# A change to a kernel

A Trainium2 kernel in raw Bass. Each change is traced through the code before it is run; then its result is given, and at the end why.

## The inputs

From the reference program:

~~~python
D_MODEL = 1024
BATCH = 1
SEQ = 128
DEPTH = 1
DEC_BATCH = 1
DEC_SEQ = 256
PAST_LEN = 128
GRID_W = 64
N_HEADS_A = 8
HEAD_DIM_A = 64
D_ATT = N_HEADS_A * HEAD_DIM_A
KH_MAX = 8
KW = 16
Q_BLOCK = 128
D_RNN = 512
N_RG_BLOCKS = 8
RG_BLOCK = D_RNN // N_RG_BLOCKS
CONV_W = 4
CONV_PAD = (2, 1)
RG_C = 8.0
N_EXPERTS = 64
TOP_K = 8
N_GROUPS = 8
TOPK_GROUP = 4
D_EXPERT = 256
D_SHARED = 256
ROUTED_SCALE = 2.5
N_MOD = 6
EPS = 1e-6
NEG = -1e30
D_IN = 3 * D_ATT + 2 * D_RNN + 2 * D_MODEL
SPLITS = (D_ATT, 2 * D_ATT, 3 * D_ATT, 3 * D_ATT + D_RNN, 3 * D_ATT + 2 * D_RNN, 3 * D_ATT + 2 * D_RNN + D_MODEL)
kernel_name = "hybrid_natten_rglru_moe_diffusion_step"
~~~

The reference program's inputs, by name, type and shape:

~~~text
x_prompt: float32 [1, 128, 1024]
x_sample: float32 [1, 256, 1024]
cache_k: float32 [1, 1, 128, 8, 64]
cache_v: float32 [1, 1, 128, 8, 64]
state_h_fwd: float32 [1, 1, 512]
state_h_bwd: float32 [1, 1, 512]
c: float32 [1, 1024]
c_ctx: float32 [1024]
norm1_g: float32 [1, 1024]
norm2_g: float32 [1, 1024]
final_g: float32 [1024]
w_ada: float32 [1, 1024, 6144]
b_ada: float32 [1, 6144]
w_in: float32 [1, 1024, 4608]
rpb: float32 [1, 8, 15, 31]
conv_w: float32 [1, 4, 512]
conv_b: float32 [1, 512]
rg_wa: float32 [1, 2, 8, 64, 64]
rg_ba: float32 [1, 2, 512]
rg_wx: float32 [1, 2, 8, 64, 64]
rg_bx: float32 [1, 2, 512]
rg_lam: float32 [1, 2, 512]
w_pa: float32 [1, 512, 1024]
w_pb: float32 [1, 512, 1024]
w_out: float32 [1, 1024, 1024]
w_router: float32 [1, 1024, 64]
b_router: float32 [1, 64]
w_gate_e: float32 [1, 64, 1024, 256]
w_up_e: float32 [1, 64, 1024, 256]
w_down_e: float32 [1, 64, 256, 1024]
w_gate_s: float32 [1, 1024, 256]
w_up_s: float32 [1, 1024, 256]
w_down_s: float32 [1, 256, 1024]
~~~

## The kernel

This version passes the check below. Parts that the changes do not touch are left out, as marked.

~~~python
from contextlib import ExitStack
import concourse.bass as bass
from concourse import mybir
# ... lines 4 to 9 stand in the diff
P = 128
D = 1024
KD = D // P
NCTX, NLAT = 128, 256
NTOK = NCTX + NLAT
TT = NTOK // P
H, DH = 8, 64
DATT = H * DH
GW = 64
KH, KW = 8, 16
DRNN = 512
CT = DRNN // P
NE, TOPK, NG = 64, 8, 8
GE = NE // NG
FE = 256
EPS = 1e-6
RG_C = 8.0
SCALED = 2.5
# ... lines 28 to 38 stand in the diff
def hybrid_step(nc, x_prompt, x_sample, cache_k, cache_v, state_f, state_b, c, c_ctx,
                norm1_g, norm2_g, final_g, w_ada, b_ada, w_in, rpb, conv_w, conv_b,
                rg_wa, rg_ba, rg_wx, rg_bx, rg_lam, w_pa, w_pb, w_out,
                w_router, b_router, w_gate_e, w_up_e, w_down_e, w_gate_s, w_up_s, w_down_s,
                y_prompt, y_sample, new_k, new_v, new_hf, new_hb):
    ctx = ExitStack()
    with ctx:
# ... lines 46 to 48 left out
        def at(name, shape, kb, dt=F32):
            return nc.alloc_sbuf_tensor_at(name, shape, dt, offset=int(base + kb * KB))
        def sem(name):
            return ctx.enter_context(nc.semaphore(name))
        bank = [ctx.enter_context(nc.psum_tensor(f"bank{i}", [P, 512], F32)) for i in range(8)]
        x_sb = at("x_sb", [P, TT, D], 0)
        shared_sb = at("shared_sb", [P, TT, D], 12)
        gate_ffn = at("gate_ffn", [P, 2, D], 24)
        final_g_sb = at("final_g_sb", [P, D], 32)
        small = 36.0
        place, limit = [small], [44]
        def little(name, shape, dt=F32, size=4):
            n = 1
            for s in shape[1:]:
                n *= s
            t = at(name, shape, place[0], dt)
            place[0] += ((n * size + 31) // 32 * 32) / KB
            assert place[0] <= limit[0], name
            return t
        ident = little("ident", [P, P])
# ... lines 69 to 78 left out
        rstd = little("rstd", [P, 3, TT])
# ... lines 80 to 90 left out
        h_last_rows = little("h_last_rows", [8, P])
        neg_max = little("neg_max", [P, 2])
        row_sum = little("row_sum", [P, 2])
        row_inv = little("row_inv", [P, 2])
# ... lines 95 to 104 stand in the diff
        h_t = at("h_t", [P, KD, NTOK], EX + 48)
        merged = at("merged", [P, KD, NTOK], EX + 48)
        h2_t = at("h2_t", [P, KD, NTOK], EX + 48)
        xhat = at("xhat", [P, TT, D], EX + 60)
# ... lines 109 to 128 left out
        ob_t = at("ob_t", [P, CT, NTOK], EX + 141.25)
        oa_t = at("oa_t", [P, 4, NTOK], EX + 147.5)
        b_row = at("b_row", [2, 2, 512], EX + 153.5)
        m_row = at("m_row", [2, D], EX + 157.5)
        block_w = at("block_w", [P, 2, 2, CT, P], 12)
# ... lines 134 to 157 stand in the diff
        group_top = little("group_top", [P, TT, NG, 8])
        group_score = little("group_score", [P, TT, 16])
# ... lines 160 to 172 left out
        before = little("before", [P, P], BF16, 2)
        before_f = little("before_f", [P, P])
        ones_b = little("ones_b", [P, P], BF16, 2)
        tok_i = little("tok_i", [P, 3, TT], I32)
        tok_hi = little("tok_hi", [P, TT])
# ... lines 178 to 184 stand in the diff
        items = ([("ada", i) for i in range(4)] + [("in", i) for i in range(9)]
                 + [("ada", i) for i in range(4, 12)] + [("pa", 0), ("pb", 0)]
# ... lines 187 to 196 left out
        S = {n: sem(n) for n in """x_loaded cond_loaded vec_loaded cache_loaded bias_loaded block_loaded
            late_loaded router_loaded rpb_loaded
            pool_step ident_made pick_made consts mask_made rpb_zero blocks_zero tables_made xg_zero
            sumsq1 rstd1 xhat1 xt1 sumsq2 rstd2 xhat2 xt2 sumsq3 rstd3
            cond_silu ada_mm ada_row m_spread mod_copied h_ready vec_mm vec_copied soft_in soft_exp soft_ln
            decay_ready w_mm w_evac ckt_mm ckt_evac kn_mm kn_evac kv_stored rpb_stored
            s_mm s_ready max_ready exp_done p_ready pt_mm pt_evac o_mm o_evac
            pads_zero conv_done gates_mm gates_tanh e2_done e2_capped root_done a_done gelu_done ob_ready
            hl_ready hl_mm hl_copied hl_stored
# ... lines 206 to 218 stand in the diff
            def go(ins):
                count[0] += 1
                ins.then_inc(s, 1)
                eng.wait_ge(s, count[0])
# ... lines 223 to 230 left out
        def _(sp):
            def stream_item(n):
                kind, i = items[n]
                slot, ready = stream[n % SLOTS], stream_ready[n % SLOTS]
                if n >= SLOTS:
                    sp.wait_ge(S[used[n - SLOTS][0]], used[n - SLOTS][1])
                cols = slice(i * 512, (i + 1) * 512)
                as_k = {"pa": 4, "pb": 4}.get(kind, KD)
                dst = slot[:, :].rearrange("p (k n) -> p k n", k=as_k)
# ... lines 240 to 249 left out
                elif kind == "out":
                    sp.dma_start(dst, w_out[0].rearrange("(k p) n -> p k n", p=P)[:, :, cols]).then_inc(ready, 16)
                elif kind == "sgu":
                    sp.dma_start(slot[:, 0:2048], w_gate_s[0].rearrange("(p k) n -> p (k n)", k=KD)).then_inc(ready, 16)
                    sp.dma_start(slot[:, 2048:4096], w_up_s[0].rearrange("(p k) n -> p (k n)", k=KD)).then_inc(ready, 16)
                else:
                    sp.dma_start(slot[:, 0:2048].rearrange("p (k n) -> p k n", k=2),
# ... lines 257 to 283 stand in the diff
            sp.wait_ge(S["out_stored"], 16 * TT)
        @block.gpsimd
        def _(pool):
# ... lines 287 to 299 left out
            for r in range(2):
                rows = slice(GW * r, GW * r + GW)
                low = col_mask[rows, 0:GW - KW]
                go(pool.affine_select(out=low, in_=low, compare_op=ALU.is_ge, fill=-BIG, base=KW // 2,
                                      pattern=[[1, GW - KW]], channel_multiplier=-1))
                high = col_mask[rows, KW:GW]
                ins = pool.affine_select(out=high, in_=high, compare_op=ALU.is_ge, fill=-BIG, base=KW // 2 - 1 - KW,
# ... lines 307 to 327 left out
            go(pool.affine_select(out=before_f[:, :], in_=before_f[:, :], compare_op=ALU.is_gt, fill=0.0, base=0,
                                  pattern=[[1, P]], channel_multiplier=-1))
            pool.tensor_copy(before[:, :], before_f[:, :]).then_inc(S["tables_made"], 1)
            pool.memset(group_score[:, :, 8:16], LOWEST).then_inc(S["tables_made"], 1)
            rms(1, S["sumsq2"])
            for i in range(2):
                pool.memset(xg[i][:, :], 0.0).then_inc(S["xg_zero"], 1)
            pool.wait_ge(S["npass_ready"], 1)
            passes = pool.value_load(npass_i[0:1, 0:1], min_val=1, max_val=MAXPASS)
            pool.wait_ge(S["h2_stored"], 16 * TT)
            pool.wait_ge(S["xg_zero"], 2)
            for i in range(2):
                pool.dma_start(y_sb[i][:, 0:KD], h2_dram[0:P, 0:KD]).then_inc(scattered[i], 16)
            def gather(i, u):
# ... lines 342 to 362 stand in the diff
            rms(2, S["sumsq3"])
        @block.scalar
        def _(act):
            for t in range(TT):
                src = x_prompt[0] if t == 0 else x_sample[0, (t - 1) * P:t * P, :]
                act.dma_start(x_sb[:, t, :], src).then_inc(S["x_loaded"], 16)
# ... lines 369 to 396 left out
            def squares(n, junk, signal):
                for t in range(TT):
                    act.activation(junk[:, t, :], x_sb[:, t, :], ACT.Square,
                                   accum_out=sumsq[:, n, t:t + 1]).then_inc(signal, 1)
# ... lines 401 to 510 left out
            act.activation(h_last_rows[:, :], bank[6][0:8, 0:P], ACT.Copy).then_inc(S["hl_copied"], 1)
# ... lines 512 to 514 left out
            act.wait_ge(S["merge_done"], KD)
# ... lines 516 to 522 stand in the diff
            for t in range(TT):
                for half in range(2):
                    n = 2 * t + half
                    act.wait_ge(S["h2r_mm"], n + 1)
                    act.activation(h2_row[:, t, 512 * half:512 * half + 512], bank[6 + n % 2][:, :],
                                   ACT.Copy).then_inc(S["h2r_evac"], 1)
                act.wait_ge(S["h2r_evac"], 2 * t + 2)
                act.dma_start(h2_dram[t * P:(t + 1) * P, :], h2_row[:, t, :]).then_inc(S["h2_stored"], 16)
            for m in range(2):
                act.wait_ge(S["sh_mm"], m + 1)
                act.activation(hs_g[:, m, :], bank[2 + m][:, 0:NTOK], ACT.Silu).then_inc(S["sh_silu"], 1)
            act.wait_ge(S["kv_stored"], 32)
            for n in range(6):
                act.wait_ge(S["shd_mm"], n + 1)
                act.activation(shared_sb[:, n // 2, 512 * (n % 2):512 * (n % 2) + 512], bank[6 + n % 2][:, :],
                               ACT.Copy).then_inc(S["shd_evac"], 1)
# ... lines 539 to 563 stand in the diff
        def _(pe):
# ... lines 565 to 569 left out
            pe.transpose(bank[7][:, 0:NVEC], vec_rows[:, :], ident[0:NVEC, 0:NVEC]).then_inc(S["vec_mm"], 1)
# ... lines 571 to 720 left out
            for t in range(TT):
                pe.wait_ge(S["xhat2"], t + 1)
                for half in range(2):
                    n = 2 * t + half
                    if n >= 2:
                        pe.wait_ge(S["h2_ready"], n - 1)
                    else:
# ... lines 728 to 734 stand in the diff
            for t in range(TT):
                for k in range(KD):
                    mm = pe.matmul(bank[0][:, t * NE:(t + 1) * NE], h2_t[:, k, t * P:(t + 1) * P], w_router_sb[:, k, :],
                                   start=(k == 0), stop=(k == KD - 1))
            mm.then_inc(S["router_mm"], 1)
            pe.wait_ge(S["hl_copied"], 1)
            for n in range(6):
                t, half = divmod(n, 2)
# ... lines 743 to 748 left out
            for m in range(4):
                kind, half = divmod(m, 2)
# ... lines 751 to 764 left out
            for n in range(6):
                t, half = divmod(n, 2)
                if n < 2:
                    pe.wait_ge(S["h2r_evac"], 5 + n)
                else:
                    pe.wait_ge(S["shd_evac"], n - 1)
                for k in range(2):
                    mm = pe.matmul(bank[6 + n % 2][:, :], hs_t[:, k, t * P:(t + 1) * P],
                                   w[:, k * D + 512 * half:k * D + 512 * half + 512], start=(k == 0), stop=(k == 1))
                mm.then_inc(S["shd_mm"], 1)
            pe.wait_ge(S["npass_ready"], 1)
# ... lines 776 to 821 stand in the diff
            CW, CB, BA, BX, LAM, H0 = 0, 16, 20, 28, 36, 44
            dve.wait_ge(S["vec_mm"], 1)
            dve.tensor_copy(vec_t[:, :], bank[7][:, 0:NVEC]).then_inc(S["vec_copied"], 1)
            dve.wait_ge(S["vec_copied"], 1)
# ... lines 826 to 837 stand in the diff
            dve.tensor_scalar(decay[:, :], softplus[:, :], -RG_C / 2, None, ALU.mult).then_inc(S["decay_ready"], 1)
            def row(cidx):
# ... lines 840 to 842 left out
                dve.tensor_tensor(m_row[:, 512 * (cidx % 2):512 * (cidx % 2) + 512], bank[6][0:2, :],
                                  b_row[:, cidx % 2, :], ALU.add).then_inc(S["ada_row"], 1)
# ... lines 845 to 852 left out
            for t in range(TT):
                cond = int(t > 0)
                for k in range(KD):
                    dve.wait_ge(S["xt1"], 2 * t + k // 4 + 1)
                    ins = dve.tensor_scalar(h_t[:, k, t * P:(t + 1) * P], bank[2 * t + k // 4][:, (k % 4) * P:(k % 4 + 1) * P],
# ... lines 858 to 922 left out
            for lo, hi, at_tok in ((0, NCTX, 0), (LAT0, RC, NCTX)):
                dst = ob_t[:, :, at_tok:at_tok + hi - lo]
# ... lines 925 to 935 left out
            for n in range(6):
                half, t = divmod(n, 3)
                cols = slice(512 * half, 512 * half + 512)
                dve.wait_ge(S["out_mm"], n + 1)
                go(dve.tensor_tensor(gated[:, n, :], bank[n % 4][:, :], gate_mix[:, int(t > 0), cols], ALU.mult))
                dve.tensor_tensor(x_sb[:, t, cols], x_sb[:, t, cols], gated[:, n, :], ALU.add).then_inc(S["out_done"], 1)
            dve.wait_ge(S["mod_copied"], 4)
            scales(scale2, 4, g2_sb)
# ... lines 944 to 950 stand in the diff
                    n = 2 * t + k // 4
                    dve.wait_ge(S["xt2"], n + 1)
                    ins = dve.tensor_scalar(h2_t[:, k, t * P:(t + 1) * P], bank[4 + n % 2][:, (k % 4) * P:(k % 4 + 1) * P],
                                            scale2[:, k, cond:cond + 1], mod_t[:, 3, k, cond:cond + 1], ALU.mult, ALU.add)
                    if k % 4 == 3:
                        ins.then_inc(S["h2_ready"], 1)
# ... lines 957 to 960 left out
            for t in range(TT):
                for g in range(NG):
                    ins = dve.max(group_top[:, t, g, :], biased[:, t, g * GE:(g + 1) * GE])
            go(ins)
            go(dve.tensor_tensor(group_score[:, :, 0:NG], group_top[:, :, :, 0], group_top[:, :, :, 1], ALU.add))
            for t in range(TT):
                ins = dve.max(best_groups[:, t, :], group_score[:, t, 0:8])
            go(ins)
            go(dve.memset(best_groups[:, :, 4:8], LOWEST))
            for t in range(TT):
                ins = dve.match_replace(group_left[:, t, 0:12], best_groups[:, t, :], group_score[:, t, 0:12], BIG)
# ... lines 972 to 985 left out
            dve.tensor_copy(chosen_b[:, :, :], chosen[:, :, :]).then_inc(S["chosen_ready"], 1)
# ... lines 987 to 996 left out
            for t in range(TT):
                ins = dve.tensor_tensor_scan(order[:, t, :], ones_row[:, :], chosen[:, t, :], 0.0, ALU.mult, ALU.add)
# ... lines 999 to 1016 left out
            dve.wait_ge(S["rank_mm"], 1)
            go(dve.scalar_tensor_tensor(rank_f[:, :, :], bank[1][:, 0:TT * NE].rearrange("p (t e) -> p t e", t=TT), 1.0,
                                        chosen[:, :, :], ALU.add, ALU.mult))
            for pas in range(MAXPASS):
                go(dve.tensor_scalar(rank_tab[:, pas * NE:(pas + 1) * NE, :].rearrange("p e t -> p t e"), rank_f[:, :, :],
                                     -1.0 - CAP * pas, None, ALU.add))
            go(dve.memset(rank_tab[:, NBLK:NTAB, :], -1.0))
            go(dve.tensor_reduce(npass_f[:, 0:1], bank[1][:, TT * NE:(TT + 1) * NE], AX, ALU.max))
            go(dve.tensor_scalar(npass_f[:, 1:2], npass_f[:, 0:1], CAP + 0.5, None, ALU.is_gt))
            go(dve.tensor_scalar(npass_f[:, 2:3], npass_f[:, 0:1], 2 * CAP + 0.5, 1.0, ALU.is_gt, ALU.add))
            go(dve.tensor_tensor(npass_i[:, 0:1], npass_f[:, 1:2], npass_f[:, 2:3], ALU.add))
            dve.engine_nop().then_inc(S["tables_ready"], 1)
            dve.engine_nop().then_inc(S["npass_ready"], 1)
            passes = dve.value_load(npass_i[0:1, 0:1], min_val=1, max_val=MAXPASS)
            def select(i, u):
                dve.tensor_tensor(onehot[u % 2][:, :, :], slot_no[:, :, :],
# ... lines 1033 to 1039 stand in the diff
                dve.wait_ge(S["num_step"], 3 * i + 2)
                dve.tensor_scalar(slot_row[:, u:u + 1], slot_val[:, u:u + 1], float(128 * 128), None, ALU.add).then_inc(S["num_step"], 1)
# ... lines 1042 to 1081 stand in the diff
                dve.scalar_tensor_tensor(x_sb[:, t, :], x_sb[:, t, :], rstd[:, 2, t:t + 1], final_g_sb[:, :],
                                         ALU.mult, ALU.mult).then_inc(S["y_done"], 1)
# ... lines 1084 to 1103 left out
~~~

## The check

Each version is built for the chip and then run in the instruction-level simulator with its race detector on. The run must end, and the outputs must be finite and agree with the reference within bounds. A version can fail by a data race, a semaphore race, a deadlock, NaN or inf, wrong values, a read of memory that it has not written, or a refusal by the build. The simulator fills memory that was never written with NaN and refuses most reads of bytes that still belong to an earlier tile.

## Change 1, to the kernel above

~~~diff
--- before.py
+++ after.py
@@ -4,6 +4,7 @@
 F32 = mybir.dt.float32
 BF16 = mybir.dt.bfloat16
 I32 = mybir.dt.int32
+F32R = mybir.dt.float32r
 ALU = mybir.AluOpType
 ACT = mybir.ActivationFunctionType
 AX = mybir.AxisListType.X
@@ -28,11 +29,13 @@
 BIG = 1e30
 CAP = P
 MAXPASS = NTOK // CAP
-RING = 4
+RAW = 2
+UN = 8
+NK = 3
 NBLK = NE * MAXPASS
 RC = 387
 LAT0 = 131
-NTAB = NBLK + 3
+NTAB = NBLK + 4
 NVEC = 52
 LOWEST = -3.0e38
 NSTEP = 24
@@ -95,10 +98,10 @@
         router_b = little("router_b", [P, NE])
         npass_f = little("npass_f", [P, 4])
         npass_i = little("npass_i", [P, 1], I32)
-        slot_val = little("slot_val", [P, RING])
-        slot_row = little("slot_row", [P, RING], I32)
-        slot_tok = little("slot_tok", [P, RING], I32)
-        slot_gate = little("slot_gate", [P, RING])
+        slot_val = little("slot_val", [P, UN])
+        slot_row = little("slot_row", [P, UN], I32)
+        slot_tok = little("slot_tok", [P, UN], I32)
+        slot_gate = little("slot_gate", [P, UN])
         EX = 44
         SLOTS = 3
         stream = [at(f"stream{i}", [P, 4096], EX + 16 * i) for i in range(SLOTS)]
@@ -134,24 +137,27 @@
         k_new = at("k_new", [P, DATT], 20)
         rpb_pad = at("rpb_pad", [7 * H, P], 22)
         col_mask = at("col_mask", [P, GW], 22.5)
-        ring_at = [72, 48, 24, 0]
-        ring_w = [at(f"ring_w{i}", [P, 2, KD, FE], EX + ring_at[i]) for i in range(RING)]
-        ring_d = [at(f"ring_d{i}", [P, 2, D], EX + ring_at[i] + 16) for i in range(RING)]
-        xg = [at(f"xg{i}", [P, D], EX + 96 + 4 * i) for i in range(2)]
-        hs_t = at("hs_t", [P, 2, NTOK], EX + 104)
-        hs_g = at("hs_g", [P, 2, NTOK], EX + 107)
-        h2_row = at("h2_row", [P, TT, D], EX + 112)
-        xg_t = [at(f"xg_t{i}", [P, KD, CAP], EX + 104 + 4 * i) for i in range(2)]
-        y_sb = [at(f"y_sb{i}", [P, D], EX + 112 + 4 * i) for i in range(2)]
-        act_sb = at("act_sb", [P, 2, FE], EX + 120)
-        silu_sb = at("silu_sb", [P, 2, FE], EX + 122)
-        act_t = at("act_t", [P, 2, 2, CAP], EX + 124)
+        w_hi = [at(f"w_hi{j}", [P, 2048], EX + 16 * j, F32R) for j in range(NK)]
+        w_lo = [at(f"w_lo{j}", [P, 2048], EX + 16 * j + 8, F32R) for j in range(NK)]
+        xg = [at(f"xg{i}", [P, D], EX + 48 + 4 * i) for i in range(2)]
+        act_sb = at("act_sb", [P, FE], EX + 56)
+        silu_sb = at("silu_sb", [P, FE], EX + 57)
+        raw = [[at(f"raw{i}_{j}", [P, 2048], EX + 60 + 24 * i + 8 * j) for j in range(NK)] for i in range(RAW)]
+        xhat2 = at("xhat2", [P, TT, D], EX + 105)
+        hs_t = at("hs_t", [P, 2, NTOK], EX + 108)
+        hs_g = at("hs_g", [P, 2, NTOK], EX + 111)
+        h2_row = at("h2_row", [P, TT, D], EX + 150.5)
+        x_hi = at("x_hi", [P, KD * CAP], EX + 108, F32R)
+        x_lo = at("x_lo", [P, KD * CAP], EX + 112, F32R)
+        y_sb = [at(f"y_sb{i}", [P, D], EX + 116 + 4 * i) for i in range(2)]
+        a_hi = at("a_hi", [P, 2 * CAP], EX + 124, F32R)
+        a_lo = at("a_lo", [P, 2 * CAP], EX + 125, F32R)
         rank_tab = at("rank_tab", [P, NTAB, TT], EX + 126)
         row_tab = at("row_tab", [P, NTAB, TT, 5], EX + 128.5, BF16)
         onehot = [at(f"onehot{i}", [P, TT, CAP], EX + 134.5 + 0.75 * i, BF16) for i in range(2)]
         slot_no = at("slot_no", [P, TT, CAP], EX + 136)
         place[0] = EX + 137.5
-        limit[0] = EX + 163
+        limit[0] = EX + 150.5
         w_router_sb = little("w_router_sb", [P, KD, NE])
         score = little("score", [P, TT, NE])
         biased = little("biased", [P, TT, NE])
@@ -178,7 +184,8 @@
         tok_lo = little("tok_lo", [P, TT])
         g_rest = little("g_rest", [P, TT, NE])
         rank_f = little("rank_f", [P, TT, NE])
-        picked = at("picked", [P, TT, TOPK, D], EX)
+        picked_at = [60, 68, 84, 92, 76, 100, 0, 8, 16, 24, 32, 40]
+        picked = [[at(f"picked{q}_{t}", [P, 2, D], EX + picked_at[TT * q + t]) for t in range(TT)] for q in range(TOPK // 2)]
         rpb_dram = nc.dram_tensor("rpb_dram", (7 * H, GW * P), F32, kind="Internal").ap()
         h2_dram = nc.dram_tensor("h2_dram", (NTOK, D), F32, kind="Internal").ap()
         y_dram = nc.dram_tensor("y_dram", (NTOK * TOPK, D), F32, kind="Internal").ap()
@@ -206,13 +213,16 @@
             merge_mm merge_done bc_mm bc_evac out_mm out_done h2_ready h2r_mm h2r_evac h2_stored
             router_mm score_done chosen_ready rank_mm npass_ready tables_ready
             sh_mm sh_silu sh_act shd_mm shd_evac
-            dve_step pool_turn sp_turn num_step onehot_ready idx_mm idx_ready xgt_mm xgt_evac gu_mm silu_done act_ready
-            at_mm at_evac y_mm y_ready x2_ready y_done out_stored""".split()}
+            dve_step pool_turn sp_turn num_step onehot_ready idx_mm idx_ready xgt_mm x_hi_ready x_lo_ready silu_done act_ready
+            at_mm a_hi_ready a_lo_ready y_ready x2_ready y_done out_stored""".split()}
         stream_ready = [sem(f"stream_ready{i}") for i in range(SLOTS)]
         gathered = [sem(f"gathered{i}") for i in range(2)]
         scattered = [sem(f"scattered{i}") for i in range(2)]
-        picked_loaded = [sem(f"picked_loaded{i}") for i in range(TT)]
-        ring_ready = [sem(f"ring_ready{i}") for i in range(RING)]
+        picked_loaded = [[sem(f"picked_loaded{q}_{t}") for t in range(TT)] for q in range(TOPK // 2)]
+        raw_ready = [[sem(f"raw_ready{i}_{j}") for j in range(NK)] for i in range(RAW)]
+        hi_ready = [sem(f"hi_ready{j}") for j in range(NK)]
+        lo_ready = [sem(f"lo_ready{j}") for j in range(NK)]
+        chunk_used = [sem(f"chunk_used{j}") for j in range(NK)]
         block = ctx.enter_context(nc.Block())
         def link(eng, s):
             count = [0]
@@ -257,27 +267,57 @@
                                  w_down_s[0].rearrange("(k p) n -> p k n", p=P)).then_inc(ready, 16)
             for n in range(len(items)):
                 stream_item(n)
+            def load_chunk(i, u, j, e):
+                if e is None:
+                    e = slice(u, u + 1)
+                    if u >= RAW:
+                        sp.wait_ge(lo_ready[j], i - RAW + 1)
+                else:
+                    sp.wait_ge(lo_ready[j], i - (RAW - 1))
+                    sp.sem_inc(S["sp_turn"], 1)
+                dst, ready = raw[u % RAW][j], raw_ready[u % RAW][j]
+                if j < 2:
+                    for g, w in enumerate((w_gate_e, w_up_e)):
+                        rows = w[0, e].rearrange("a (p h k) n -> (a p) h (k n)", h=2, k=KD // 2)[:, j, :]
+                        sp.dma_start(dst[:, g * 1024:(g + 1) * 1024], rows).then_inc(ready, 16)
+                else:
+                    sp.dma_start(dst[:, :].rearrange("p (k n) -> p k n", k=2),
+                                 w_down_e[0, e].rearrange("a (k p) n -> p (a k) n", p=P)).then_inc(ready, 16)
+            def load_turn(b, first):
+                for u in range(UN):
+                    if first and u == 0:
+                        sp.wait_ge(S["ob_ready"], 1)
+                        sp.wait_ge(S["ob_ready"], 1)
+                    if first and u == 1:
+                        sp.wait_ge(S["xt2"], 6)
+                    for j in range(NK):
+                        load_chunk(u if first else b[0] * NE + b[1] * UN + u, u, j,
+                                   None if first else bass.ds(b[1] * UN + u, 1))
+            load_turn(None, True)
             sp.wait_ge(S["npass_ready"], 1)
             passes = sp.value_load(npass_i[0:1, 0:1], min_val=1, max_val=MAXPASS)
-            sp.wait_ge(S["shd_mm"], 6)
-            sp.wait_ge(S["h2r_mm"], 6)
-            with sp.Fori(0, passes) as pas:
-                with sp.Fori(0, NE // RING) as b:
-                    for u in range(RING):
-                        sp.wait_ge(S["y_mm"], pas * NE + b * RING + (u + 1))
+            with sp.Fori(1, NE // UN) as b:
+                load_turn((0, b), False)
+            with sp.If(passes >= 2):
+                with sp.Fori(1, passes) as pas:
+                    with sp.Fori(0, NE // UN) as b:
+                        load_turn((pas, b), False)
+            sp.end_ifs()
+            by_token = y_dram.rearrange("(t p k) n -> t p k n", p=P, k=TOPK)
+            for q in range(TOPK // 2):
+                for par in range(2):
+                    sp.wait_ge(scattered[par], passes * (NE // 2 * 16) + 16 * (1 - (TOPK // 2 - 1 - q)))
+                    sp.sem_inc(S["sp_turn"], 1)
+                for t in range(TT):
+                    n = TT * q + t
+                    if n < 6:
+                        j = (0, 1, 0, 1, 2, 2)[n]
+                        sp.wait_ge(lo_ready[j], passes * NE - (1 if n in (0, 1, 4) else 0))
                         sp.sem_inc(S["sp_turn"], 1)
-                        e = bass.ds(b * RING + u, 1)
-                        sp.dma_start(ring_w[u][:, 0, :, :].rearrange("p k n -> p (k n)"),
-                                     w_gate_e[0, e].rearrange("a (p k) n -> (a p) (k n)", k=KD)).then_inc(ring_ready[u], 16)
-                        sp.dma_start(ring_w[u][:, 1, :, :].rearrange("p k n -> p (k n)"),
-                                     w_up_e[0, e].rearrange("a (p k) n -> (a p) (k n)", k=KD)).then_inc(ring_ready[u], 16)
-                        sp.dma_start(ring_d[u][:, :, :],
-                                     w_down_e[0, e].rearrange("a (k p) n -> p (a k) n", p=P)).then_inc(ring_ready[u], 16)
-            for s in scattered:
-                sp.wait_ge(s, passes * (NE // 2 * 16) + 16)
-            by_token = y_dram.rearrange("(t p k) n -> t p (k n)", p=P, k=TOPK)
-            for t in range(TT):
-                sp.dma_start(picked[:, t, :, :].rearrange("p k n -> p (k n)"), by_token[t]).then_inc(picked_loaded[t], 16)
+                    else:
+                        sp.wait_ge(chunk_used[n // 2 - 3], passes * NE)
+                        sp.sem_inc(S["sp_turn"], 1)
+                    sp.dma_start(picked[q][t][:, :, :], by_token[t][:, 2 * q:2 * q + 2, :]).then_inc(picked_loaded[q][t], 16)
             for t in range(TT):
                 sp.wait_ge(S["y_done"], t + 1)
                 sp.dma_start(out_rows(t), x_sb[:, t, :]).then_inc(S["out_stored"], 16)
@@ -342,21 +382,28 @@
                 pool.wait_ge(S["idx_ready"], i + 1)
                 pool.sem_inc(S["pool_turn"], 1)
                 pool.indirect_dma_start(xg[u % 2][:, :], None, h2_dram[:, :],
-                                        bass.IndirectOffsetOnAxis(ap=slot_tok[:, u % RING:u % RING + 1], axis=0),
+                                        bass.IndirectOffsetOnAxis(ap=slot_tok[:, u % UN:u % UN + 1], axis=0),
                                         bounds_check=NTOK - 1, oob_is_err=False).then_inc(gathered[u % 2], 16)
+            def scatter(i, u):
+                pool.wait_ge(S["y_ready"], i + 1)
+                pool.sem_inc(S["pool_turn"], 1)
+                pool.indirect_dma_start(y_dram[:, :],
+                                        bass.IndirectOffsetOnAxis(ap=slot_row[:, u % UN:u % UN + 1], axis=0),
+                                        y_sb[u % 2][:, :], None, bounds_check=NTOK * TOPK - 1,
+                                        oob_is_err=False).then_inc(scattered[u % 2], 16)
+            def block_turn(b, first):
+                for u in range(UN):
+                    i = u if first else b * UN + u
+                    pool.wait_ge(S["xgt_mm"], i + 1)
+                    gather(i + 2, u + 2)
+                    if not (first and u == 0):
+                        scatter(i - 1, u - 1)
             gather(0, 0)
             gather(1, 1)
-            with pool.Fori(0, passes * (NE // RING)) as b:
-                for u in range(RING):
-                    i = b * RING + u
-                    pool.wait_ge(S["xgt_mm"], i + 1)
-                    gather(i + 2, u + 2)
-                    pool.wait_ge(S["y_ready"], 2 * i + 4)
-                    pool.sem_inc(S["pool_turn"], 1)
-                    pool.indirect_dma_start(y_dram[:, :],
-                                            bass.IndirectOffsetOnAxis(ap=slot_row[:, u:u + 1], axis=0),
-                                            y_sb[u % 2][:, :], None, bounds_check=NTOK * TOPK - 1,
-                                            oob_is_err=False).then_inc(scattered[u % 2], 16)
+            block_turn(0, True)
+            with pool.Fori(1, passes * (NE // UN)) as b:
+                block_turn(b, False)
+            scatter(passes * NE - 1, UN - 1)
             for s in gathered:
                 pool.wait_ge(s, passes * (NE // 2 * 16) + 16)
                 pool.sem_inc(S["pool_turn"], 1)
@@ -516,7 +563,7 @@
             act.wait_ge(S["m_spread"], 6)
             act.dma_start(w_router_sb[:, :, :], w_router[0].rearrange("(p k) n -> p k n", k=KD)).then_inc(S["router_loaded"], 16)
             act.wait_ge(S["out_done"], 6)
-            squares(1, xhat, S["sumsq2"])
+            squares(1, xhat2, S["sumsq2"])
             act.wait_ge(S["router_mm"], 1)
             act.activation(score[:, :, :].rearrange("p t e -> p (t e)"), bank[0][:, 0:TT * NE],
                            ACT.Sigmoid).then_inc(S["score_done"], 1)
@@ -539,25 +586,53 @@
             act.wait_ge(S["npass_ready"], 1)
             passes = act.value_load(npass_i[0:1, 0:1], min_val=1, max_val=MAXPASS)
             act.wait_ge(S["h2_stored"], 16 * TT)
-            def x_half(i, u):
+            def hi(i, u, j, first):
+                if first:
+                    act.wait_ge(raw_ready[u % RAW][j], (16 if j == 2 else 32) * (u // RAW + 1))
+                    if u:
+                        act.wait_ge(chunk_used[j], u)
+                else:
+                    act.wait_ge(raw_ready[u % RAW][j], (i - u % RAW) * ((16 if j == 2 else 32) // RAW) + (16 if j == 2 else 32))
+                    act.wait_ge(chunk_used[j], i)
+                act.activation(w_hi[j][:, :], raw[u % RAW][j][:, :], ACT.Copy).then_inc(hi_ready[j], 1)
+            def x_high(i):
                 act.wait_ge(S["xgt_mm"], i + 1)
-                act.activation(xg_t[u % 2][:, 0:4, :].rearrange("p k s -> p (k s)"), bank[0][:, :],
-                               ACT.Copy).then_inc(S["xgt_evac"], 1)
-            x_half(0, 0)
-            with act.Fori(0, passes * (NE // RING)) as b:
-                for u in range(RING):
-                    i = b * RING + u
-                    act.wait_ge(S["gu_mm"], i + 1)
-                    act.activation(silu_sb[:, u % 2, :], bank[2 + u % 2][:, 0:FE], ACT.Silu).then_inc(S["silu_done"], 1)
-                    x_half(i + 1, u + 1)
-                    act.wait_ge(S["y_mm"], i + RING + 1)
-                    act.wait_ge(scattered[u % 2], 32 * b + 16 * (u // 2 + 1))
-                    act.wait_ge(S["idx_ready"], i + 1)
-                    act.activation(y_sb[u % 2][:, 0:512], bank[5][:, :], ACT.Copy,
-                                   scale=slot_gate[:, u:u + 1]).then_inc(S["y_ready"], 1)
+                for half in range(2):
+                    act.activation(x_hi[:, half * 512:half * 512 + 512], bank[half][:, :], ACT.Copy).then_inc(S["x_hi_ready"], 1)
+            def rows_out(i, u, first):
+                act.wait_ge(chunk_used[2], i + 1)
+                act.wait_ge(S["idx_ready"], i + 1)
+                act.wait_ge(scattered[u % 2], 16 * (u // 2 + 1) if first else (i - u % 2) * 8 + 16)
+                for half in range(2):
+                    ins = act.activation(y_sb[u % 2][:, half * 512:half * 512 + 512], bank[5 + half][:, :], ACT.Copy,
+                                         scale=slot_gate[:, u:u + 1])
+                ins.then_inc(S["y_ready"], 1)
+            def block_turn(b, first):
+                for u in range(UN):
+                    i = u if first else b * UN + u
+                    head = first and u == 0
+                    if not head:
+                        hi(i - 1, (u - 1) % UN, 2, first and u > 0)
+                    hi(i + 1, u + 1, 0, first)
+                    act.wait_ge(chunk_used[1], i + 1)
+                    act.activation(silu_sb[:, :], bank[2 + u % 2][:, 0:FE], ACT.Silu).then_inc(S["silu_done"], 1)
+                    x_high(i + 1)
+                    hi(i + 1, u + 1, 1, first)
+                    if not head:
+                        rows_out(i - 1, (u - 1) % UN, first)
+                    act.wait_ge(S["at_mm"], i + 1)
+                    act.activation(a_hi[:, :], bank[4][:, 0:FE], ACT.Copy).then_inc(S["a_hi_ready"], 1)
+            hi(0, 0, 0, True)
+            hi(0, 0, 1, True)
+            x_high(0)
+            block_turn(0, True)
+            with act.Fori(1, passes * (NE // UN)) as b:
+                block_turn(b, False)
+            hi(passes * NE - 1, UN - 1, 2, False)
+            rows_out(passes * NE - 1, UN - 1, False)
             act.wait_ge(S["x2_ready"], 3)
             for t in range(TT):
-                act.activation(picked[:, t, 1, :], x_sb[:, t, :], ACT.Square,
+                act.activation(picked[0][t][:, 0, :], x_sb[:, t, :], ACT.Square,
                                accum_out=sumsq[:, 2, t:t + 1]).then_inc(S["sumsq3"], 1)
             act.wait_ge(S["hl_stored"], 32)
         @block.tensor
@@ -728,7 +803,7 @@
                         pe.wait_ge(S["bc_evac"], 8)
                     for j in range(4):
                         k = 4 * half + j
-                        mm = pe.transpose(bank[4 + n % 2][:, j * P:(j + 1) * P], xhat[:, t, k:D:KD], ident[:, :])
+                        mm = pe.transpose(bank[4 + n % 2][:, j * P:(j + 1) * P], xhat2[:, t, k:D:KD], ident[:, :])
                     mm.then_inc(S["xt2"], 1)
             pe.wait_ge(S["h2_ready"], 6)
             pe.wait_ge(S["router_loaded"], 16)
@@ -776,46 +851,66 @@
             passes = pe.value_load(npass_i[0:1, 0:1], min_val=1, max_val=MAXPASS)
             pe.wait_ge(S["shd_evac"], 6)
             pe.wait_ge(S["tables_ready"], 1)
-            pe.sem_inc(S["y_mm"], RING)
-            pe.sem_inc(S["y_ready"], 2)
             def block_rows(i, u):
                 pe.wait_ge(S["onehot_ready"], i + 1)
                 for t in range(TT):
                     mm = pe.matmul(bank[7][:, 0:5], onehot[u % 2][:, t, :], row_tab[:, bass.ds(i, 1), t, :]
                                    .rearrange("p a c -> p (a c)"), start=(t == 0), stop=(t == TT - 1))
                 mm.then_inc(S["idx_mm"], 1)
-            def turn_tokens(b, u):
-                pe.wait_ge(gathered[u % 2], 32 * b + 16 * (u // 2 + 1))
+            def turn_tokens(i, u, first):
+                pe.wait_ge(gathered[u % 2], 16 * (u // 2 + 1) if first else (i - u % 2) * 8 + 16)
                 for k in range(KD):
                     mm = pe.transpose(bank[k // 4][:, (k % 4) * P:(k % 4 + 1) * P], xg[u % 2][:, k * P:(k + 1) * P], ident[:, :])
                 mm.then_inc(S["xgt_mm"], 1)
-            block_rows(0, 0)
-            pe.wait_ge(S["idx_ready"], 1)
-            block_rows(1, 1)
-            turn_tokens(0, 0)
-            with pe.Fori(0, passes * (NE // RING)) as b:
-                for u in range(RING):
-                    i = b * RING + u
-                    pe.wait_ge(ring_ready[u], 48 * b + 48)
-                    pe.wait_ge(S["xgt_evac"], 2 * i + 2)
-                    for k in range(KD):
-                        mm = pe.matmul(bank[2 + u % 2][:, :].rearrange("p (g n) -> p g n", g=2), xg_t[u % 2][:, k, :],
-                                       ring_w[u][:, :, k, :], start=(k == 0), stop=(k == KD - 1))
-                    mm.then_inc(S["gu_mm"], 1)
-                    turn_tokens(b, u + 1)
+            def three_products(out, high, low, w_high, w_low, start, stop):
+                pe.matmul(out, low, w_high, start=start, stop=False)
+                pe.matmul(out, high, w_low, start=False, stop=False)
+                return pe.matmul(out, high, w_high, start=False, stop=stop)
+            def gate_up(i, u, j):
+                pe.wait_ge(lo_ready[j], i + 1)
+                if j == 0:
+                    pe.wait_ge(S["x_hi_ready"], 2 * i + 2)
+                    pe.wait_ge(S["x_lo_ready"], 2 * i + 2)
+                wide = [w[j][:, :].rearrange("p (g k n) -> p g k n", g=2, n=FE) for w in (w_hi, w_lo)]
+                for k in range(KD // 2):
+                    cols = slice((4 * j + k) * CAP, (4 * j + k + 1) * CAP)
+                    mm = three_products(bank[2 + u % 2][:, :].rearrange("p (g n) -> p g n", g=2), x_hi[:, cols], x_lo[:, cols],
+                                        wide[0][:, :, k, :], wide[1][:, :, k, :], j == 0 and k == 0, j == 1 and k == 3)
+                mm.then_inc(chunk_used[j], 1)
+            def down(i, first):
+                pe.wait_ge(lo_ready[2], i + 1)
+                pe.wait_ge(S["a_lo_ready"], i + 1)
+                if not first:
+                    pe.wait_ge(S["y_ready"], i)
+                for half in range(2):
+                    for k in range(2):
+                        cols, wc = slice(k * CAP, (k + 1) * CAP), slice(k * D + 512 * half, k * D + 512 * half + 512)
+                        mm = three_products(bank[5 + half][:, :], a_hi[:, cols], a_lo[:, cols],
+                                            w_hi[2][:, wc], w_lo[2][:, wc], k == 0, k == 1)
+                mm.then_inc(chunk_used[2], 1)
+            def block_turn(b, first):
+                for u in range(UN):
+                    i = u if first else b * UN + u
+                    gate_up(i, u, 0)
+                    gate_up(i, u, 1)
+                    turn_tokens(i + 1, u + 1, first)
+                    if not (first and u == 0):
+                        down(i - 1, first and u == 1)
                     pe.wait_ge(S["act_ready"], i + 1)
                     for k in range(2):
-                        mm = pe.transpose(bank[4][:, k * P:(k + 1) * P], act_sb[:, u % 2, k * P:(k + 1) * P], ident[:, :])
+                        mm = pe.transpose(bank[4][:, k * P:(k + 1) * P], act_sb[:, k * P:(k + 1) * P], ident[:, :])
                     mm.then_inc(S["at_mm"], 1)
-                    pe.wait_ge(S["idx_ready"], i + 2)
-                    block_rows(i + 2, u + 2)
-                    pe.wait_ge(S["at_evac"], i + 1)
-                    pe.wait_ge(S["y_ready"], 2 * i + 2)
-                    for half in range(2):
-                        for k in range(2):
-                            mm = pe.matmul(bank[5 + half][:, :], act_t[:, u % 2, k, :], ring_d[u][:, k, 512 * half:512 * half + 512],
-                                           start=(k == 0), stop=(k == 1))
-                    mm.then_inc(S["y_mm"], 1)
+                    pe.wait_ge(S["idx_ready"], i + 3)
+                    block_rows(i + 3, u + 3)
+            block_rows(0, 0)
+            for i in (1, 2):
+                pe.wait_ge(S["idx_ready"], i)
+                block_rows(i, i)
+            turn_tokens(0, 0, True)
+            block_turn(0, True)
+            with pe.Fori(1, passes * (NE // UN)) as b:
+                block_turn(b, False)
+            down(passes * NE - 1, False)
         @block.vector
         def _(dve):
             go = link(dve, S["dve_step"])
@@ -826,12 +921,12 @@
             go(dve.tensor_scalar(neg_lam[:, :], vec_t[:, LAM:LAM + 8], -1.0, None, ALU.mult))
             dve.tensor_tensor(abs_lam[:, :], vec_t[:, LAM:LAM + 8], neg_lam[:, :], ALU.max).then_inc(S["soft_in"], 1)
             go(dve.tensor_scalar(half_b[:, :], vec_t[:, BA:BA + 16], 0.5, None, ALU.mult))
-            def normalise(n, t, signal):
-                dve.tensor_scalar(xhat[:, t, :], x_sb[:, t, :], rstd[:, n, t:t + 1], None, ALU.mult).then_inc(signal, 1)
+            def normalise(n, t, dst, signal):
+                dve.tensor_scalar(dst[:, t, :], x_sb[:, t, :], rstd[:, n, t:t + 1], None, ALU.mult).then_inc(signal, 1)
             dve.wait_ge(S["rstd1"], 1)
             dve.wait_ge(S["sumsq1"], 3)
             for t in range(TT):
-                normalise(0, t, S["xhat1"])
+                normalise(0, t, xhat, S["xhat1"])
             dve.wait_ge(S["soft_ln"], 1)
             go(dve.scalar_tensor_tensor(softplus[:, :], neg_lam[:, :], 0.0, softplus[:, :], ALU.max, ALU.add))
             go(dve.tensor_scalar(decay2[:, :], softplus[:, :], -RG_C, None, ALU.mult))
@@ -944,7 +1039,7 @@
             dve.wait_ge(S["rstd2"], 1)
             dve.wait_ge(S["sumsq2"], 3)
             for t in range(TT):
-                normalise(1, t, S["xhat2"])
+                normalise(1, t, xhat2, S["xhat2"])
             for t in range(TT):
                 cond = int(t > 0)
                 for k in range(KD):
@@ -1033,7 +1128,7 @@
                                   rank_tab[:, bass.ds(i, 1), :].rearrange("p a t -> p (a t)").unsqueeze(2)
                                   .to_broadcast([P, TT, CAP]), ALU.is_equal).then_inc(S["onehot_ready"], 1)
             def numbers(i, u):
-                u = u % RING
+                u = u % UN
                 dve.wait_ge(S["idx_mm"], i + 1)
                 dve.tensor_reduce(slot_val[:, u:u + 1], bank[7][:, 0:2], AX, ALU.add).then_inc(S["num_step"], 1)
                 dve.tensor_reduce(slot_gate[:, u:u + 1], bank[7][:, 2:5], AX, ALU.add).then_inc(S["num_step"], 1)
@@ -1042,40 +1137,55 @@
                 dve.wait_ge(S["num_step"], 3 * i + 3)
                 dve.tensor_single_scalar(slot_tok[:, u:u + 1], slot_row[:, u:u + 1], 3,
                                          op=ALU.logical_shift_right).then_inc(S["idx_ready"], 1)
-            def x_half(i, u):
-                dve.wait_ge(S["xgt_mm"], i + 1)
-                dve.tensor_copy(xg_t[u % 2][:, 4:8, :].rearrange("p k s -> p (k s)"), bank[1][:, :]).then_inc(S["xgt_evac"], 1)
+            def lo(i, u, j):
+                dve.wait_ge(hi_ready[j], i + 1)
+                dve.tensor_tensor(w_lo[j][:, :], raw[u % RAW][j][:, :], w_hi[j][:, :].bitcast(F32),
+                                  ALU.subtract).then_inc(lo_ready[j], 1)
+            def x_low(i):
+                for half in range(2):
+                    cols = slice(half * 512, half * 512 + 512)
+                    dve.wait_ge(S["x_hi_ready"], 2 * i + 1 + half)
+                    dve.tensor_tensor(x_lo[:, cols], bank[half][:, :], x_hi[:, cols].bitcast(F32),
+                                      ALU.subtract).then_inc(S["x_lo_ready"], 1)
+            def block_turn(b, first):
+                for u in range(UN):
+                    i = u if first else b * UN + u
+                    if not (first and u == 0):
+                        lo(i - 1, u - 1, 2)
+                    lo(i + 1, u + 1, 0)
+                    dve.wait_ge(S["silu_done"], i + 1)
+                    dve.tensor_tensor(act_sb[:, :], silu_sb[:, :], bank[2 + u % 2][:, FE:2 * FE],
+                                      ALU.mult).then_inc(S["act_ready"], 1)
+                    x_low(i + 1)
+                    lo(i + 1, u + 1, 1)
+                    dve.wait_ge(S["a_hi_ready"], i + 1)
+                    dve.tensor_tensor(a_lo[:, :], bank[4][:, 0:FE], a_hi[:, :].bitcast(F32), ALU.subtract).then_inc(S["a_lo_ready"], 1)
+                    numbers(i + 3, u + 3)
+                    select(i + 4, u + 4)
             select(0, 0)
             select(1, 1)
             numbers(0, 0)
             select(2, 2)
             numbers(1, 1)
-            x_half(0, 0)
-            with dve.Fori(0, passes * (NE // RING)) as b:
-                for u in range(RING):
-                    i = b * RING + u
-                    dve.wait_ge(S["silu_done"], i + 1)
-                    dve.tensor_tensor(act_sb[:, u % 2, :], silu_sb[:, u % 2, :], bank[2 + u % 2][:, FE:2 * FE],
-                                      ALU.mult).then_inc(S["act_ready"], 1)
-                    x_half(i + 1, u + 1)
-                    dve.wait_ge(S["at_mm"], i + 1)
-                    dve.tensor_copy(act_t[:, u % 2, :, :].rearrange("p k s -> p (k s)"), bank[4][:, 0:FE]).then_inc(S["at_evac"], 1)
-                    dve.wait_ge(scattered[u % 2], 32 * b + 16 * (u // 2 + 1))
-                    numbers(i + 2, u + 2)
-                    select(i + 3, u + 3)
-                    dve.wait_ge(S["y_mm"], i + RING + 1)
-                    dve.wait_ge(scattered[u % 2], 32 * b + 16 * (u // 2 + 1))
-                    dve.tensor_scalar(y_sb[u % 2][:, 512:D], bank[6][:, :], slot_gate[:, u:u + 1], None,
-                                      ALU.mult).then_inc(S["y_ready"], 1)
-            for t in range(TT):
-                dve.wait_ge(picked_loaded[t], 16)
-                if t == 0:
-                    dve.wait_ge(S["shd_evac"], 6)
-                    dve.wait_ge(S["bc_evac"], 8)
-                for k in range(TOPK):
-                    go(dve.tensor_tensor(shared_sb[:, t, :], shared_sb[:, t, :], picked[:, t, k, :], ALU.add))
-                go(dve.tensor_tensor(shared_sb[:, t, :], shared_sb[:, t, :], gate_ffn[:, int(t > 0), :], ALU.mult))
-                dve.tensor_tensor(x_sb[:, t, :], x_sb[:, t, :], shared_sb[:, t, :], ALU.add).then_inc(S["x2_ready"], 1)
+            select(3, 3)
+            numbers(2, 2)
+            lo(0, 0, 0)
+            lo(0, 0, 1)
+            x_low(0)
+            block_turn(0, True)
+            with dve.Fori(1, passes * (NE // UN)) as b:
+                block_turn(b, False)
+            lo(passes * NE - 1, UN - 1, 2)
+            dve.wait_ge(S["shd_evac"], 6)
+            dve.wait_ge(S["bc_evac"], 8)
+            for q in range(TOPK // 2):
+                for t in range(TT):
+                    dve.wait_ge(picked_loaded[q][t], 16)
+                    for k in range(2):
+                        go(dve.tensor_tensor(shared_sb[:, t, :], shared_sb[:, t, :], picked[q][t][:, k, :], ALU.add))
+                    if q == TOPK // 2 - 1:
+                        go(dve.tensor_tensor(shared_sb[:, t, :], shared_sb[:, t, :], gate_ffn[:, int(t > 0), :], ALU.mult))
+                        dve.tensor_tensor(x_sb[:, t, :], x_sb[:, t, :], shared_sb[:, t, :], ALU.add).then_inc(S["x2_ready"], 1)
             dve.wait_ge(S["rstd3"], 1)
             dve.wait_ge(S["sumsq3"], 3)
             for t in range(TT):
~~~

### Trace

1. The hunks in order.
   - Constants: `RING` becomes `RAW = 2`, `UN = 8`, `NK = 3`, and `NTAB` grows by one.
   - `slot_*` widens to 8 columns.
   - SBUF map: ring buffers go. `w_hi`/`w_lo` take EX+0..48, `xg` moves from EX+96 to EX+48, `act_sb`/`silu_sb` go to EX+56, `raw` takes EX+60..108, `xhat2` EX+105..117, `h2_row` EX+150.5. `x_hi`, `x_lo`, `y_sb`, `a_hi`, `a_lo` fill EX+108..126. `limit[0]` drops to EX+150.5. `picked` is split into twelve 8 KiB pieces.
   - Semaphores: per-chunk `raw_ready`, `hi_ready`, `lo_ready`, `chunk_used`.
   - SP: `load_chunk`, early first turn, a pass-dependent loop, quartered `picked` loads.
   - Pool: scatter delayed by one block.
   - ACT: squares junk goes to `xhat2`; `hi`, `x_high`, `rows_out`.
   - PE: transposes read `xhat2`; three float32r products; `down` one block late.
   - DVE: `normalise` takes a destination; `lo`, `x_low`; final sums by quarter.

2. Scatter and `y_sb` counts. Two preload DMAs put 16 on each `scattered`. `rows_out` waits `(i - u % 2) * 8 + 16`: i=0 gives 16, i=2 gives 32, i=9 (u=1) gives 80, which is the preload plus four odd scatters (1, 3, 5, 7). The last, i=63, gives 512, the preload plus 31 scatters. These match the parity of each slot.

3. Raw slots. Block i reuses the slot of i-2, and SP waits `lo_ready[j] >= i - 1`, so lo of blocks 0..i-2 is finished. `lo` follows `hi_ready`, so both readers are done. On ACT, i=8, j=2 waits `8*8+16 = 80`: slot 0 had blocks 0, 2, 4, 6 and 8, at 16 each, 80. For j=0, `8*16+32 = 160`, five loads of 32. One slot has no second load in flight, since the next load needs `lo`. Closed.

4. `w_hi`/`w_lo` reuse. `hi(i,j)` waits `chunk_used[j] >= i`, meaning block i-1's products finished. `lo` waits `hi_ready[j] >= i+1`, so it inherits that. PE waits `lo_ready[j] >= i+1`. For the last trip the blocks run one past the end: `hi(i+1)` for j=0 and 1 needs raw loads of block 64. For `passes = 1`, `load_turn` covers blocks 0..63 only. Question: does ACT wait for ever at u=7 of the last trip? `hi(64, 8, 0)` in the last trip has u+1 = 8, so `u % RAW = 0` and the wait is `64*16+32 = 1056`. Slot 0 received 32 loads of 32, total 1024.

5. Recheck of that count against the formula: `(i - u % RAW) * (32 // RAW) + 32`, called with i=64, u=8, gives 64*16+32 = 1056, while the supply from blocks 0, 2, ..., 62 is 32*32 = 1024. The loops on SP run `Fori(1, NE // UN)` for b=1..7, last block 63. `with sp.If(passes >= 2)` adds further passes only, each ending at a multiple of 64. After that SP issues `picked` loads, whose waits include `scattered` thresholds.

6. SP's printed lines after `end_ifs` increment `picked_loaded`, never `raw_ready`. The ACT code's last trip has no guard on `hi(i + 1, u + 1, 0, first)`, and `block_turn(b, False)` runs for every b up to `passes*8 - 1`. So ACT stops at block 64, before the silu of block 63. SP waits for `scattered` at q=0: `passes*512 + 16*(1-3) = 480` at one pass. Scatter 63 needs ACT's `y_ready`, but 480 needs only 29 scatters per parity after the preload. So SP is not necessarily blocked there; what it issues next is `picked`.

7. SP's `picked` waits for n=0: `lo_ready[0] >= passes*NE - 1`, 63, reached. n=2: `lo_ready[0] >= 64`, reached, because lo of block 63 follows `hi(63)`. None of these loads raises `raw_ready`. At q=2 (n=6) SP waits `chunk_used[0] >= 64` and at q=3 full scatters. Question: could `by_token` loads be a substitute for block 64? They increment only their own semaphores. Hence ACT's wait for 1056 has no printed source, and `gate_up(63)` finishing leaves `silu_done` at 63.

8. The moved `xg`. `xg0` is EX+48..52 and `xg1` EX+52..56. `h2_t` is `[P, 8, 384]` float32, 12288 bytes, EX+48..60. Pool runs `rms(1, S["sumsq2"])` and at once `pool.memset(xg[i][:, :], 0.0)`. Its next wait, `npass_ready`, stands after the memsets. DVE starts on `rstd2` with `normalise(1, ...)`; PE transposes `xhat2`; DVE writes `h2_t` after `wait_ge(S["xt2"], n + 1)`. Nothing there waits on `xg_zero`; the one printed wait for it is Pool's own.

9. Does any line order the memset against `h2_t`? On the side of `merged`, `sumsq2` follows `out_done`, so the older readers of EX+48 are done. On the side of `h2_t`, the chain rstd2 → xhat2 → xt2 → write starts at the signal of `rms`, before the memset. The Trainium skill states that engines run in parallel and synchronize only through semaphores, so Pool and DVE writes to the same bytes are unordered. PE's reads of `h2_t` for the router are unordered with it too. At EX+96 the memset did not touch `h2_t`.

10. Other places, briefly. `raw[1][2]` at EX+100..108 overlaps `xhat2`, closed by `wait_ge(S["xt2"], 6)` before u=1. The float32r products read tiles written as float32r by ACT and DVE. The total under the lowered `limit[0]` includes left-out `little` lines and cannot be formed. What `ob_ready` 1 covers for block 0's raw is likewise in left-out lines.

11. Ranking. The memset against `h2_t` arises on every schedule as an unordered pair, long before the expert loop, and the detector meets it first. The unfed wait of steps 5 to 7 would come only at the last block. The forecast is a data race between Pool's `xg` memset and DVE's or PE's use of `h2_t`.

Verdict before the run: it fails with a data race (chance of passing: 4 in 100).

### Result

The version failed with a data race.

~~~text
RaceCondition: Single-core race (core 0)
WRITE(h2_t_92) without proper synchronization with prior op WRITE(xg0_128) which is Pool instruction #35, but this WRITE is only synchronized with Pool instructions through #34.
Prior Instruction I-850 :  PL Memset out=[dt.float32@xg0_128_set:[[1024, 128], [1, 1024]]] mode=Const constant=0  update:S[xg_zero]++1
Current Instruction I-4849 : DVE TensorScalarPtr wait:S[xt2]>=1 out=[dt.float32@h2_t_92_set:[[3072, 128], [1, 128]]] in=[dt.float32@bank4_set:[[512, 128], [1, 128]], dt.float32@scale2_61_set:[[16, 128], [1, 1]], dt.float32@mod_t_59_set+48:[[96, 128], [1, 1]]] op0=AluOpType.mult reverse0=False op1=AluOpType.add reverse1=False apply_transpose=False is_tensor_scalar_addr=False is_scalar_tensor_tensor=False is_tensor_tensor_scan=False negate_second_output=False 
~~~

## Trying a fix

Steps 8 and 9 found it: Pool #35, the `xg0_128` memset, stands unordered before the write of `h2_t_92` that waits `S[xt2]>=1`; it must follow the last `h2_t` reads. Steps 4 to 7 found a second fault: block 64's chunks need loads, and `picked` must follow them.

~~~diff
--- before.py
+++ after.py
@@ -304,4 +304,6 @@
                         load_turn((pas, b), False)
             sp.end_ifs()
+            for j in range(2):
+                load_chunk(passes * NE, 0, j, slice(0, 1))
             by_token = y_dram.rearrange("(t p k) n -> t p k n", p=P, k=TOPK)
             for q in range(TOPK // 2):
@@ -313,5 +315,5 @@
                     if n < 6:
                         j = (0, 1, 0, 1, 2, 2)[n]
-                        sp.wait_ge(lo_ready[j], passes * NE - (1 if n in (0, 1, 4) else 0))
+                        sp.wait_ge(lo_ready[j], passes * NE + (1, 1, 0, 0, -1, 0)[n])
                         sp.sem_inc(S["sp_turn"], 1)
                     else:
@@ -371,4 +373,5 @@
             pool.memset(group_score[:, :, 8:16], LOWEST).then_inc(S["tables_made"], 1)
             rms(1, S["sumsq2"])
+            pool.wait_ge(S["shd_mm"], 6)
             for i in range(2):
                 pool.memset(xg[i][:, :], 0.0).then_inc(S["xg_zero"], 1)
~~~

`shd_mm` at 6 comes after PE's `h2_t` reads, and Pool supplies nothing that it needs behind the new wait. Two spare loads bring `raw_ready[0][0]` and `raw_ready[0][1]` to 1056 at one pass; `lo_ready` at `passes * NE + 1` then frees slot 0 and the first two `w_hi`/`w_lo` pairs for `picked`. Risks left: early quarter reads of `y_dram` beside later scatters, and regions under left-out tensors. The counts close, so passing is likelier than not. Chance of passing: 66 in 100.

The patched version ran through, but was refused by a rule of the check.

~~~text
negative_wait: it waits on a semaphore against a negative constant, or a register that may be negative, for which a chip waits for ever: leave such a wait out: ['Activation_tmp_1918', 'PE_tmp_4299', 'SP_tmp_722', 'SP_tmp_734', 'SP_tmp_751']
~~~

### A second try, on top of the first

The first try's race and the unfed wait are gone, since the version ran through; the refusal was hidden behind them, partly extended by the patch. The message names five registers, not lines. Printed candidates are waits with a negative offset on `passes`: ACT's closing `hi` and PE's closing `down`, `passes * NE - 1`; on SP the added loads and n=4 with that value, and `scattered` at `passes * 512 - 32` and `- 16`. That is one, one and three distinct values, as listed. They stay positive from one pass up, yet the rule likely does not count `passes` as at least one. SP can wait for higher counts. The other two waits are covered: `rows_out` waited `chunk_used[2]`, and `a_lo_ready` follows the previous block's `rows_out`.

~~~diff
--- before.py
+++ after.py
@@ -305,9 +305,9 @@
             sp.end_ifs()
             for j in range(2):
-                load_chunk(passes * NE, 0, j, slice(0, 1))
+                load_chunk(passes * NE + 1, 0, j, slice(0, 1))
             by_token = y_dram.rearrange("(t p k) n -> t p k n", p=P, k=TOPK)
             for q in range(TOPK // 2):
                 for par in range(2):
-                    sp.wait_ge(scattered[par], passes * (NE // 2 * 16) + 16 * (1 - (TOPK // 2 - 1 - q)))
+                    sp.wait_ge(scattered[par], passes * (NE // 2 * 16) + (16 if q == TOPK // 2 - 1 else 0))
                     sp.sem_inc(S["sp_turn"], 1)
                 for t in range(TT):
@@ -315,5 +315,5 @@
                     if n < 6:
                         j = (0, 1, 0, 1, 2, 2)[n]
-                        sp.wait_ge(lo_ready[j], passes * NE + (1, 1, 0, 0, -1, 0)[n])
+                        sp.wait_ge(lo_ready[j], passes * NE + (1 if n < 2 else 0))
                         sp.sem_inc(S["sp_turn"], 1)
                     else:
@@ -632,5 +632,6 @@
             with act.Fori(1, passes * (NE // UN)) as b:
                 block_turn(b, False)
-            hi(passes * NE - 1, UN - 1, 2, False)
+            act.wait_ge(raw_ready[1][2], passes * (NE // RAW * 16))
+            act.activation(w_hi[2][:, :], raw[1][2][:, :], ACT.Copy).then_inc(hi_ready[2], 1)
             rows_out(passes * NE - 1, UN - 1, False)
             act.wait_ge(S["x2_ready"], 3)
@@ -914,5 +915,5 @@
             with pe.Fori(1, passes * (NE // UN)) as b:
                 block_turn(b, False)
-            down(passes * NE - 1, False)
+            down(passes * NE - 1, True)
         @block.vector
         def _(dve):
~~~

No wait then has a negative offset on `passes`. The stricter SP counts are all reached without SP's later loads: `lo_ready` 64 at one pass needs only loads already issued, and `scattered` 512 only scatters through block 61. The two waits left out rest on in-order ACT and transitive ordering. The main risk is that the rule means loop waits such as `8 * b - 1`; their number on SP would fit three registers poorly. Chance of passing: 80 in 100.

The patched version passed the check.

The run confirms that the patched version finishes without a race (it was not run on a chip). The first try's lines mend the race and the unfed wait. The second try only answers the check: the refused registers are at least 63 from one pass up, and `value_load` is given `min_val=1`, so none of them would be negative on a chip. The message names no lines; that the negative offsets were meant rests on the count of five registers and on the passing run. Whether a left-out line on another engine uses `h2_t` after `shd_mm` cannot be read here; the run met no such race. The patch orders more than change 1: the memsets wait for the shared expert, and the first two quarters for block 61's scatters, where 480 and 496 sufficed. At one pass, block 64 takes two chunk loads that no product uses. The second try's four hunks, which alter five places, ran together, so none is proven alone; in-loop `down` keeps an equally covered `y_ready` wait.

## Why change 1 failed

The rule on the race is the message's: a write needs synchronization with another engine's earlier accesses to its bytes, here an earlier write. In the passing kernel the address protected these lines: `xg` at EX+96 to EX+104 did not meet `h2_t`.

The unfed wait breaks another rule: work that runs one block past the end needs a supply for each count it waits for. In the passing kernel the weights were loaded and used for the same block, and the token half that ran ahead was fed by `gather(i + 2, u + 2)`.

The refusal gives a third rule: a wait's register must be provably non-negative, not merely positive in the run. The passing kernel's printed waits had no negative offset on `passes`.

On a chip the hazard is real: the Trainium skill's architecture page has engines synchronize only through semaphores and calls unsynchronized access to the same memory a hazard. A late memset would zero `h2_t` data; timing may hide it (not run).

The trace in hindsight. Steps 8 and 9 decided the first failure, and step 11 ranked it rightly. The order inside `rms` is in left-out lines, and the clause on `merged` in step 9 rests partly on left-out lines too.

Steps 4 to 7 found the second fault, which no run showed by itself because it was mended along with the race. They omit that SP itself would stop at n=5, whose `lo_ready[2]` wait of 64 needs the `hi` after ACT's loop. The patched version feeds block 64 with two loads of 16 on each of `raw_ready[0][0]` and `raw_ready[0][1]`.

The trace missed the refused waits. Step 6 worked out 480 and step 7 worked out 63 at one pass, both right, but neither asked whether the check could tell that the register is never negative.

To carry over. When a change moves a buffer onto the bytes of another, check that the first write of the later tenant, initial memsets included, is ordered after the last access to the earlier tenant by every engine, and not just after a signal that the same engine gave earlier.
